# A change to a kernel

A Trainium2 kernel in Tile. Each change is traced through the code before it is run; then its result is given, and at the end why.

## The inputs

From the reference program:

~~~python
D_MODEL = 1024
BATCH = 1
SEQ = 1024
DEPTH = 1
D_MIX = D_MODEL
HGRN_WIDTH = D_MIX // 2
RET_WIDTH = D_MIX - HGRN_WIDTH
HGRN_HEADS = 4
HGRN_DK = HGRN_WIDTH // HGRN_HEADS
HGRN_DV = HGRN_WIDTH // HGRN_HEADS
RET_HEADS = 4
RET_DK = RET_WIDTH // RET_HEADS
RET_DV = RET_WIDTH // RET_HEADS
CHUNK = 64
ROPE_BASE = 10000.0
PROJ_SIZES = (HGRN_HEADS * HGRN_DK, HGRN_HEADS * HGRN_DK, HGRN_HEADS * HGRN_DV, HGRN_HEADS * HGRN_DV,
              RET_HEADS * RET_DK, RET_HEADS * RET_DK, RET_HEADS * RET_DV, RET_HEADS * RET_DV)
D_PROJ = sum(PROJ_SIZES)
N_GROUPS = 4
EXPERTS_PER_GROUP = 8
N_EXPERTS = N_GROUPS * EXPERTS_PER_GROUP
TOP_K = 2
D_EXPERT = D_MODEL // 2
MOE_BLOCK = 128
DEEPNORM_ALPHA = (2.0 * DEPTH) ** 0.25
DEEPNORM_BETA = (8.0 * DEPTH) ** -0.25
LN_EPS = 1e-5
kernel_name = "hymba_style_hgrn2_retention_hmoe_deepnorm_adaln"
~~~

The reference program's inputs, by name, type and shape:

~~~text
x: float32 [1, 1024, 1024]
c: float32 [1, 1024]
positions: int32 [1, 1024]
w_ada: float32 [1, 1024, 6144]
b_ada: float32 [1, 6144]
w_in: float32 [1, 1024, 4096]
w_out: float32 [1, 1024, 1024]
hgrn_lb: float32 [2, 512]
hgrn_norm_w: float32 [1, 512]
ret_norm_w: float32 [1, 512]
post_ln1_w: float32 [1, 1024]
post_ln1_b: float32 [1, 1024]
w_rg: float32 [1, 1024, 4]
b_rg: float32 [1, 4]
w_re: float32 [1, 1024, 32]
b_re: float32 [1, 32]
w_gate: float32 [1, 32, 1024, 512]
w_up: float32 [1, 32, 1024, 512]
w_down: float32 [1, 32, 512, 1024]
post_ln2_w: float32 [1, 1024]
post_ln2_b: float32 [1, 1024]
~~~

## The kernel

This version passes the check below. Parts that the changes do not touch are left out, as marked.

~~~python
import math
from contextlib import ExitStack
from itertools import zip_longest
import concourse.bass as bass
import concourse.tile as tile
from concourse import mybir
from concourse._compat import with_exitstack
from concourse.masks import make_identity
FT = mybir.dt.float32
FR = mybir.dt.float32r
BF = mybir.dt.bfloat16
I32 = mybir.dt.int32
AF = mybir.ActivationFunctionType
OP = mybir.AluOpType
AX = mybir.AxisListType
LNEXP = "natural_log_exp_and_others"
NSTAT = 3
# ... lines 18 to 20 left out
LOADS = ((24, 14), (10 ** 6, 11))
U0 = 9
# ... lines 23 to 30 left out
):
    nc = tc.nc
    T = x.shape[1]
    D = x.shape[2]
    NT = T // 128
    KT = D // 128
    NE = w_gate.shape[1]
    NG = 4
    EPG = NE // NG
# ... lines 40 to 44 left out
    consts = ctx.enter_context(tc.tile_pool(name="consts", bufs=1))
# ... lines 46 to 52 left out
    def pc(name="pc"):
        return psum.tile([128, 512], FT, name=name, tag="pc", bufs=4)
# ... lines 55 to 62 left out
    ident = consts.tile([128, 128], FT, name="ident")
# ... lines 64 to 67 left out
    pcol = consts.tile([128, 1], FT, name="pcol")
    nc.gpsimd.iota(pcol, pattern=[[0, 1]], base=0, channel_multiplier=1,
                   allow_small_or_imprecise_dtypes=True)
# ... lines 71 to 169 left out
    def x_norm(n):
# ... lines 171 to 173 left out
        t0, t1 = xv(n), xv(n + 1)
# ... lines 175 to 178 left out
    def split(raw, name, eng=nc.vector):
        hi, lo = stile(FR, name + "h"), stile(FR, name + "l")
        nc.scalar.activation(hi, raw, AF.Copy)
        eng.tensor_tensor(lo, raw, hi.bitcast(FT), op=OP.subtract)
        return hi, lo
# ... lines 184 to 216 left out
    def hX(half, a, kt):
        key = half, a, kt // 4
        if key not in hs_t:
# ... lines 220 to 222 left out
    with tc.tile_pool(name="pA", bufs=1) as pA:
# ... lines 224 to 311 left out
    with tc.tile_pool(name="pB", bufs=1) as pB:
        def t512(tag, bufs=1, dt=FT):
# ... lines 314 to 392 left out
        def hgrn_exp(u):
            h = u["hh"]
            s1, kp, qp = u["s1"], u["kp"], u["qp"]
# ... lines 396 to 560 left out
        def o_transposed(n, ot):
            for s in range(2):
                ps = pp()
                for j in range(4):
                    kt = 4 * s + j
                    src = ot[:, kt * 128:(kt + 1) * 128] if kt < 7 else ogl[:, n // 4, n % 4, :]
# ... lines 567 to 574 left out
        with tc.manual_schedule(engines={mybir.EngineType.Activation}):
            for n in range(17):
# ... lines 577 to 631 left out
                if n == 15:
                    oT.append(oT_tile(0))
                    ot0 = stile(FT, "ot0")[:, :D - 128]
                    nc.sync.dma_start(ot0, o_s[0][0:128, :D - 128])
                prev = u
    accx.close()
    lgp = ctx.enter_context(tc.tile_pool(name="lgp", bufs=1, reuse_waits="tile"))
    NV = NT * NE
    def rpl(name, shape, dt=FT):
        return lgp.tile(shape, dt, name=name)
    desc8 = rpl("desc8", [128, 8])
    trib = rpl("trib", [128, 128], BF)
    oneb = rpl("oneb", [128, 128], BF)
    iot = rpl("iot", [128, 128])
    iob = rpl("iob", [128, 128], BF)
    tok = rpl("tok", [128, NT, 2], BF)
    ROW = [rpl(f"row{i}", [128, NT, 128], BF) for i in range(2)]
# ... lines 649 to 651 left out
    def route_consts():
        nc.gpsimd.iota(desc8, pattern=[[-1, 8]], base=8, channel_multiplier=0, allow_small_or_imprecise_dtypes=True)
        nc.gpsimd.tensor_scalar(trib, jp, 0.0, None, op0=OP.is_gt)
        nc.gpsimd.memset(oneb, 1.0)
        nc.gpsimd.iota(iot, pattern=[[1, 128]], base=0, channel_multiplier=0, allow_small_or_imprecise_dtypes=True)
        nc.gpsimd.tensor_scalar(iob, iot, 0.0, None, op0=OP.add)
        nc.gpsimd.iota(tok[:, :, 0], pattern=[[128, NT]], base=-4096, channel_multiplier=0,
                       allow_small_or_imprecise_dtypes=True)
        nc.gpsimd.iota(tok[:, :, 1], pattern=[[0, NT]], base=0, channel_multiplier=1,
# ... lines 661 to 667 left out
    room = [(128,)] * NSTAT + [r for n, r in ROOM for _ in range(n)]
    singles = [o for o in range(NSTAT, NE) if len(room[o]) == 1]
    doubles = [o for o in range(NSTAT, NE) if len(room[o]) == 2]
    order = list(range(NSTAT)) + singles
    for j, o in enumerate(doubles):
        order.insert(NSTAT + DFIRST + DSTEP * j, o)
    xg1 = rpl("xg1", [128, D])
    eid = lgp.tile([1, NE], I32, name="eid")
    class Stream:
        def __init__(self):
            self.seq, self.at, self.raw, self.hl, self.reg = [], {}, [], [], {}
            for b in range(NE + 1):
                for m, p in ((0, b), (1, b), (2, b - 1)):
                    if 0 <= p < NE:
                        self.at[p, m] = len(self.seq)
                        self.seq += [(p, m, 0), (p, m, 1)]
        def load(self, k, dma=nc.sync):
            while len(self.raw) <= min(k, len(self.seq) - 1):
                b, m, i = self.seq[len(self.raw)]
                e = order[b]
                if e >= NSTAT:
                    if b not in self.reg:
                        self.reg[b] = nc.values_load(eid[0:1, e:e + 1], engines=[mybir.EngineType.SP],
                                                     min_val=0, max_val=NE - 1)
                    e = self.reg[b]
                raw = stile(FT, "mraw")
                dma.dma_start(raw, wstat[m][bass.ds(e, 1), :, i, :].rearrange("o p d -> (o p) d"))
                self.raw.append(raw)
        def split(self, k, eng=nc.vector):
# ... lines 697 to 703 stand in the diff
        def done(self, b, m, i):
            k = self.at[b, m] + i
            self.split(k + 1 + AHEAD)
            self.load(k + next(a for last, a in LOADS if k < last))
    stream = Stream()
    gates = [rpl("gate1", [128, NT]), rpl("gate2", [128, NT])]
    M = [rpl(f"M{i}", [128, NT, NG, EPG]) for i in range(2)]
    Ms = [m.rearrange("p c g i -> p c (g i)") for m in M]
    rk = rpl("rk", [128, NT, NE])
    cnt = rpl("cnt", [128, NE])
    gparts = rpl("gparts", [128, 2, NT, 3], BF)
    def gate_parts(r, dst, src):
        nc.vector.tensor_copy(dst[0], src)
        nc.vector.tensor_sub(r, src, dst[0])
# ... lines 718 to 720 left out
    def match(Pm, io, v, c0, c1):
        for c in range(c0, c1):
            nc.vector.tensor_scalar(Pm[:, c, :], io[:, :Pm.shape[2]], v[:, c], None, op0=OP.is_equal)
# ... lines 724 to 728 left out
    def gather(gix, xg):
        nc.gpsimd.indirect_dma_start(
            out=xg, out_offset=None, in_=h_s[:, :],
            in_offset=bass.IndirectOffsetOnAxis(ap=gix, axis=0),
            bounds_check=T - 1, oob_is_err=False)
    def table(dst, fact, o0, o1):
        for i in range(2):
            for c in range(NT):
                nc.tensor.matmul(dst, ROW[i][:, c, :], fact[i][:, c, :, o0:o1],
                                 start=(i + c == 0), stop=(i == 1 and c == NT - 1))
    def rank_of(c0, c1):
        cs = slice(c0, c1)
        n = c1 - c0
        tm = [pC.tile([128, n, NE], FT, name=f"tm{i}", tag=("pm", "rem")[i], bufs=1) for i in range(2)]
        for i in range(2):
            nc.vector.tensor_mul(tm[i], Ms[i][:, cs], rk[:, cs])
        for i in range(2):
            nc.vector.tensor_reduce(rank[i][:, cs], tm[i], axis=AX.X, op=OP.add)
        for i in range(2):
            row_of(i, cs)
        for i in range(2):
            facts_of(fact_s[i][:, cs], tok[:, cs], Ms[i][:, cs, :NSTAT])
    def row_of(i, cs):
        n = cs.stop - cs.start
        nc.vector.tensor_tensor(ROW[i][:, cs], iob[:, None, :].to_broadcast([128, n, 128]),
                                rank[i][:, cs].unsqueeze(2).to_broadcast([128, n, 128]), op=OP.is_equal)
    def facts_of(dst, src, m):
# ... lines 756 to 762 stand in the diff
    def bc(ap, k):
        return ap.unsqueeze(2).to_broadcast([128, ap.shape[1], k])
    def route_choice(c0, c1):
        n = c1 - c0
        cs = slice(c0, c1)
        def first_max(src, k, name):
            m = rtile(name + "m", [n])
            nc.vector.tensor_reduce(m, src, axis=AX.X, op=OP.max)
            oh = rtile(name + "oh", [n, k])
            nc.vector.tensor_tensor(oh, src, bc(m, k), op=OP.is_equal)
            nc.vector.tensor_mul(oh, oh, desc8[:, None, 8 - k:].to_broadcast([128, n, k]))
            km = rtile(name + "k", [n])
            nc.vector.tensor_reduce(km, oh, axis=AX.X, op=OP.max)
            nc.vector.tensor_tensor(oh, oh, bc(km, k), op=OP.is_equal)
            return m, oh
        gm, ohg = first_max(gl[:, cs], NG, "g")
        em = rtile("em", [n, NG, EPG])
        nc.vector.tensor_mul(em, el[:, cs], ohg.unsqueeze(3).to_broadcast([128, n, NG, EPG]))
        es = rtile("es", [n, EPG])
        nc.vector.tensor_reduce(es, em.rearrange("p c g i -> p c i g"), axis=AX.X, op=OP.add)
        nc.vector.tensor_sub(gd[:, cs], gl[:, cs], bc(gm, NG))
        v1, oh1 = first_max(es, EPG, "a")
        nc.vector.scalar_tensor_tensor(es, oh1, -1e30, es, op0=OP.mult, op1=OP.add)
        v2, oh2 = first_max(es, EPG, "b")
        for i, oh in enumerate((oh1, oh2)):
            for g in range(NG):
# ... lines 789 to 827 stand in the diff
        if c0 == 0:
            for j in range(n):
                w = (n - j) * NE
                nc.tensor.matmul(prk[:, j * NE:n * NE], oneb if j else trib,
                                 Mb[:, :n - j].rearrange("p c e -> p (c e)"), start=(j == 0), stop=(j == n - 1),
                                 skip_group_check=True)
        else:
            for g in range(n + 1):
                pg = prk[:, g * NE:(g + 1) * NE]
                if g < n:
                    nc.tensor.matmul(pg, trib, Mb[:, c0 + g], start=True, stop=False)
                for c in range(g):
                    nc.tensor.matmul(pg, oneb, Mb[:, c0 + c], start=(g == n and c == 0), stop=False)
                nc.tensor.matmul(pg, oneb, Mbs, start=False, stop=True)
        return prk[:, :n * NE].rearrange("p (c e) -> p c e", c=n), prk[:, n * NE:(n + 1) * NE]
    def route_keep(c0, c1, prk):
        nc.vector.tensor_copy(rk[:, c0:c1], prk[0])
        if c0:
            nc.vector.tensor_copy(cnt, prk[1])
    def route_gates():
        nc.scalar.activation(gd, gd, AF.Exp)
        nc.scalar.activation(ee, ee, AF.Exp)
        pst = rtile("pst", [NT])
        nc.vector.tensor_reduce(pst, gd, axis=AX.X, op=OP.add)
        nc.vector.reciprocal(pst, pst)
        den = rtile("den", [NT])
        nc.vector.tensor_scalar(den, ee, 1.0, None, op0=OP.add)
        nc.vector.reciprocal(den, den)
        nc.vector.tensor_mul(gates[0], pst, den)
        nc.vector.tensor_mul(gates[1], gates[0], ee)
        for i in range(2):
            gate_parts(rtile("gr", [NT]), [gparts[:, i, :, k] for k in range(3)], gates[i])
    scope = ExitStack()
    with tc.tile_pool(name="pC", bufs=1, reuse_waits="tile") as pC:
        loads = {}
        def c_load(n):
            dma = nc.sync if n < 2 else nc.gpsimd
            ot = None
            if n:
                ot = pC.tile([128, D - 128], FT, name="ot", tag="ot", bufs=2)
                dma.dma_start(ot, o_s[n // 4][(n % 4) * 128:(n % 4 + 1) * 128, :D - 128])
            xt = pC.tile([128, D], FT, name="xt", tag="xt", bufs=2)
# ... lines 870 to 875 left out
        nc.sync.dma_start(rows[1], bcast_row(post_ln1_w[0], D))
        nc.sync.dma_start(rows[2], bcast_row(post_ln1_b[0], D))
        nc.sync.dma_start(rows[3], bcast_row(mod_s[2], D))
        nc.sync.dma_start(rows[0], bcast_row(mod_s[1], D))
        nc.gpsimd.memset(xg1, 0.0)
        lg = pC.tile([128, NT, 36], FT, name="lg")
        wrt = pC.tile([128, KT, 36], FT, name="wrt")
        brt = pC.tile([128, 36], FT, name="brt")
# ... lines 884 to 887 left out
        gl = lg[:, :, 0:NG]
        el = lg[:, :, NG:].rearrange("p c (g i) -> p c g i", g=NG)
        Mb = pC.tile([128, NT, NE], BF, name="Mb")
        Mbs = pC.tile([128, NE], BF, name="Mbs")
        gd = pC.tile([128, NT, NG], FT, name="gd")
        ee = pC.tile([128, NT], FT, name="ee")
        fact_s = [pC.tile([128, NT, 2, NSTAT], BF, name=f"fact_s{i}") for i in range(2)]
        hl0 = pC.tile([128, 2, NSTAT], FT, name="hl0")
        oT.append(oT_tile(1))
# ... lines 897 to 901 left out
        def c_mm(n, xt, at, fill=()):
            bb = n % 2
            t = pC.tile([128, D], FT, name="t", tag="t", bufs=2)
            py = [pp(), pp()]
            todo = [(s, kt, wa, xa) for s in range(2) for kt in range(KT) for wa, xa in PASSES]
            if n == NT - 1:
                todo.sort(key=lambda r: r[1] // 2)
            cnt_ = [0, 0]
            for s, kt, wa, xa in todo:
                sl = slice(s * 512, (s + 1) * 512)
                nc.tensor.matmul(py[s], oT[bb][:, xa, kt, :], gout[kt // 2][wa][:, kt % 2, sl],
                                 start=(cnt_[s] == 0), stop=(cnt_[s] == 3 * KT - 1))
                cnt_[s] += 1
                if cnt_[s] == 3 * KT:
                    nc.vector.scalar_tensor_tensor(t[:, sl], xt[:, sl], ALPHA, py[s], op0=OP.mult, op1=OP.add)
                now = sum(cnt_)
                if now in at:
                    at[now]()
                if fill and now >= F0 and (now - F0) % FS == 0:
                    next(fill, None)
            for _ in fill:
                pass
            return t
        def c_st1(t):
            m1 = pC.tile([128, 2], FT, name="m1", tag="m1", bufs=2)
            r1 = pC.tile([128, 1], FT, name="r1", tag="r1", bufs=2)
            ln_stats(pC, t, m1)
            rstd_of(r1, m1[:, 1:2])
            return m1, r1
        def c_ln1(t, m1, r1):
            nc.vector.scalar_tensor_tensor(t, t, m1[:, 0:1], rows[1], op0=OP.subtract, op1=OP.mult)
            nc.vector.scalar_tensor_tensor(t, t, r1, rows[2], op0=OP.mult, op1=OP.add)
        def c_st2(t):
            m2 = pC.tile([128, 2], FT, name="m2", tag="m2", bufs=2)
            r2 = pC.tile([128, 1], FT, name="r2", tag="r2", bufs=2)
            ln_stats(pC, t, m2)
            rstd_of(r2, m2[:, 1:2])
            return m2, r2
        def h_store(n):
            nc.sync.dma_start(h_s[n * 128:(n + 1) * 128, :], h2t[n])
# ... lines 942 to 948 stand in the diff
                nmr2 = pC.tile([128, 1], FT, name="nmr2", tag="nmr2", bufs=2)
                nc.vector.scalar_tensor_tensor(nmr2, m2[:, 0:1], -1.0, r2, op0=OP.mult, op1=OP.mult)
                nc.scalar.activation(h2, t, AF.Identity, bias=nmr2, scale=r2)
                nc.gpsimd.tensor_tensor(h2, h2, rows[3], op=OP.mult)
                nc.gpsimd.tensor_tensor(h2, h2, rows[0], op=OP.add)
# ... lines 954 to 956 left out
        def ax_store(n):
            nc.sync.dma_start(ax_s[n * 128:(n + 1) * 128, :], xts[n])
        def c_ax(n, t):
            nc.scalar.activation(xts[n], t, AF.Copy, scale=ALPHA)
            if n < NT - 2:
                ax_store(n)
        def c_out(t):
            hT2 = pC.tile([128, KT, 128], FT, name="hT2", tag="hT2", bufs=1)
            for s in range(2):
                ps = pc()
                for j in range(4):
                    nc.tensor.transpose(ps[:, j * 128:(j + 1) * 128], t[:, 4 * s + j::KT], ident)
                nc.scalar.activation(hT2[:, 4 * s:4 * s + 4, :].rearrange("p k t -> p (k t)"), ps, AF.Copy)
            return hT2
        def c_logits(hT2):
            pl = pc()
            for kt in range(KT):
                if kt:
                    yield
                nc.tensor.matmul(pl[:, :36], hT2[:, kt, :], wrt[:, kt, :], start=(kt == 0), stop=(kt == KT - 1))
            return pl
        def c_lg1(n, pl, m1, r1):
            lg1a(n, pl, m1)
            lg1b(n, r1)
        def lg1a(n, pl, m1):
            nc.vector.scalar_tensor_tensor(lg[:, n, :], wsum[:, 3], m1[:, 0:1], pl[:, :36], op0=OP.mult, op1=OP.subtract)
        def lg1b(n, r1):
            nc.vector.scalar_tensor_tensor(lg[:, n, :], lg[:, n, :], r1, wsum[:, 2], op0=OP.mult, op1=OP.subtract)
        def c_lg2(n, m2, r2):
            lg2a(n, m2)
            lg2b(n, r2)
        def lg2a(n, m2):
            nc.vector.scalar_tensor_tensor(lg[:, n, :], wsum[:, 1], m2[:, 0:1], lg[:, n, :], op0=OP.mult, op1=OP.add)
        def lg2b(n, r2):
            nc.vector.scalar_tensor_tensor(lg[:, n, :], lg[:, n, :], r2, brt, op0=OP.mult, op1=OP.add)
        mcol = pC.tile([128, 4, KT], FT, name="mcol")
        for i, src in enumerate((mod_s[1], mod_s[2], post_ln1_b[0], post_ln1_w[0])):
            nc.sync.dma_start(mcol[:, i, :], src.rearrange("(p k) -> p k", k=KT))
        wsh = pC.tile([128, KT, 36], FT, name="wsh", tag="pm", bufs=1)
        wred = pC.tile([128, 4, 36], FT, name="wred", tag="rem", bufs=1)
        wsum = pC.tile([128, 4, 36], FT, name="wsum")
        nc.vector.tensor_scalar(mcol[:, 1, :], mcol[:, 1, :], -1.0, None, op0=OP.mult)
        for i in range(4):
            w = wrt if i % 2 else wsh
            nc.vector.tensor_mul(w, wrt, mcol[:, i, :].unsqueeze(2).to_broadcast([128, KT, 36]))
            nc.vector.tensor_reduce(wred[:, i, :], w.rearrange("p k e -> p e k"), axis=AX.X, op=OP.add)
        def w_sums():
            ps = pc()
            nc.tensor.matmul(ps[:, :144], ones, wred.rearrange("p i e -> p (i e)"), start=True, stop=True)
# ... lines 1006 to 1012 stand in the diff
            if n < NT - 1:
                c_ln1(us[n], *s1[n])
                s2[n] = c_st2(us[n])
                c_h2(n, us[n], *s2[n])
                c_ax(n, us[n])
        def logits(n):
            pl = yield from c_logits(hT[n])
            c_lg1(n, pl, *s1[n])
            c_lg2(n, *s2[n])
        for n in range(NT - 1):
            def ahead():
                xts[n + 1] = c_in(n + 1)
                if n + 2 < NT:
                    c_load(n + 2)
            at = {3 * KT: ahead}
            if n:
                at[U0] = lambda: outer(n - 1)
            if n == 1:
                w_sums()
            t = us[n] = c_mm(n, xts[n], at, logits(n - 1) if n else ())
            s1[n] = c_st1(t)
# ... lines 1034 to 1042 stand in the diff
        a, n = NT - 2, NT - 1
        pls = {}
        def drain(g):
            while True:
                try:
                    next(g)
# ... lines 1049 to 1088 stand in the diff
        table(pi0[:, :2 * NSTAT], fact_s, 0, NSTAT)
        nc.vector.tensor_copy(hl0.rearrange("p k o -> p (k o)"), pi0[:, :2 * NSTAT])
# ... lines 1091 to 1096 stand in the diff
    nc.sync.dma_start(g2row, bcast_row(mod_s[3], D))
    rtx = ctx.enter_context(ExitStack())
    rt = rtx.enter_context(tc.tile_pool(name="rt", bufs=1, reuse_waits="tile"))
    def rtl(name, shape, dt=FT):
        return rt.tile(shape, dt, name=name)
    xgb = [xg0, xg1]
    state = {"n": 0}
    def moe_gather(gix, gt, n, do=True):
        xg = xgb[state["n"] % 2][:n]
        state["n"] += 1
# ... lines 1107 to 1109 left out
    def moe_xT(B):
        n = B["n"]
        xT = pG.tile([128, 2, KT, 128], FR, name="xT", tag="xT", bufs=2)[:, :, :, :n]
        for s in range(2):
            ps = pp()
            for j in range(4):
                nc.tensor.transpose(ps[:, j * n:(j + 1) * n], B["xg"][:, 4 * s + j::KT], ident[:n, :n])
# ... lines 1117 to 1120 left out
        B["xT"] = xT
    def moe_gu(Bs, get, between=lambda: None, last=lambda: None):
        def products(m, B):
            ps = pp()[:B["n"]]
            n = 0
            for kt in range(KT):
                if kt % 4 == 0:
                    gv = [t.rearrange("p (k f) -> p k f", k=4) for t in get(m, kt // 4, False)]
                for wa, xa in PASSES:
                    nc.tensor.matmul(ps, B["xT"][:, xa, kt, :], gv[wa][:, kt % 4, :],
                                     start=(n == 0), stop=(n == 3 * KT - 1))
                    n += 1
                if kt == 3 and B is Bs[-1]:
                    get(m, 0, True)
            if m == 0:
                B["ac"] = pG.tile([128, 512], FT, name="ac", tag="ac", bufs=2)[:B["n"]]
                nc.scalar.activation(B["ac"], ps, AF.Silu)
            else:
                if B is Bs[-1]:
                    last()
                nc.vector.tensor_mul(B["ac"], B["ac"], ps)
        for B in Bs:
            products(0, B)
            if B is Bs[0]:
                between()
            if B is Bs[-1]:
                get(0, 1, True)
            products(1, B)
    def moe_aT(B):
# ... lines 1150 to 1156 stand in the diff
        B["aT"] = aTt
# ... lines 1158 to 1164 stand in the diff
                gv = [t.rearrange("p (k f) -> p k f", k=2) for t in get(2, i, False)]
                for s in range(2):
                    for ft in range(2):
                        for wa, xa in PASSES:
                            nc.tensor.matmul(py[s], aTt[:, xa, 2 * i + ft, :], gv[wa][:, ft, s * 512:(s + 1) * 512],
                                             start=(n[s] == 0), stop=(n[s] == 11))
                            n[s] += 1
                if i == 0 and B is Bs[-1]:
# ... lines 1173 to 1178 stand in the diff
            nc.gpsimd.indirect_dma_start(
                out=ax_s[:, :], out_offset=bass.IndirectOffsetOnAxis(ap=B["gix"][:, :1], axis=0),
                in_=y, in_offset=None, bounds_check=T - 1, oob_is_err=False, compute_op=OP.add)
            if B is Bs[-1]:
                get(2, 1, True)
    def slot_info(Pms, infos):
        pi = pc()
        for k, (Pm, inf) in enumerate(zip(Pms, infos)):
            slots(pi[:Pm.shape[2], :5], Pm, inf, k * NT, len(Pms) * NT)
        return pi
    flat = [(b, q) for b in range(NE) for q in range(len(room[order[b]]))]
    blocks = {}
    TWO = sorted(doubles)
    assert TWO == list(range(NSTAT, NSTAT + len(TWO))) and len(TWO) <= 3
    def fetch(t, do=True):
        if t >= len(flat):
            return
        b, q = flat[t]
        o = order[b]
        n = room[o][q]
        col = NE + TWO.index(o) if q else o
        blocks[b, q] = moe_gather(gixs[:n, col:col + 1], gats[:n, col:col + 1], n, do)
    def tiles_of(b):
        return [blocks[b, q] for q in range(len(room[order[b]]))]
# ... lines 1203 to 1228 stand in the diff
    NTW = len(TWO)
    def facts(pi, c0, o0, o1):
        w = o1 - o0
        v = [pi[:, k * w:(k + 1) * w] for k in range(5)]
        sc = rtl(f"sc{c0}", [128, 3, w])
        nc.vector.tensor_copy(sc[:, :2], pi[:, :2 * w].rearrange("p (k o) -> p k o", k=2))
        nc.vector.tensor_copy(sc[:, 2], v[2])
# ... lines 1236 to 1245 stand in the diff
            nc.vector.tensor_reduce(place[i], tmp[i], axis=AX.X, op=OP.add)
# ... lines 1247 to 1269 stand in the diff
    ost = rpl("ost", [128, NE])
    nov_i = rpl("nov_i", [128, 1], I32)
    jt = rpl("jt", [128, 1])
    def rest():
        size = [sum(r) for r in room]
        nc.vector.memset(cov, float(size[-1]))
        for o in range(NE - 1, 0, -1):
            if size[o] != size[o - 1]:
                nc.vector.tensor_scalar(nb, og_, float(o), float(size[o - 1] - size[o]), op0=OP.is_lt, op1=OP.mult)
                nc.vector.tensor_add(cov, cov, nb)
        nc.vector.tensor_sub(cnt, cnt, cov)
        nc.vector.tensor_scalar(nb, cnt, 0.0, None, op0=OP.is_gt)
        for q in range(1, NT - 1):
            nc.vector.scalar_tensor_tensor(nb, cnt, 128.0 * q, nb, op0=OP.is_gt, op1=OP.add)
        nc.vector.tensor_tensor_scan(oend, ones[:, :NE], nb, 0.0, op0=OP.mult, op1=OP.add)
        nc.vector.tensor_sub(ost, oend, nb)
        nc.vector.scalar_tensor_tensor(ost, ost, 128.0, cov, op0=OP.mult, op1=OP.subtract)
        nc.vector.tensor_copy(nov_i, oend[:, NE - 1:NE])
        nc.vector.memset(jt, 0.0)
    getw = [(lambda m, i, done, b=b: (stream.done if done else stream.use)(b, m, i)) for b in range(NE)]
    at = {f: t for t, f in enumerate(flat)}
    for b in range(NE):
# ... lines 1292 to 1317 stand in the diff
    lPm = [t.rearrange("p (c t) -> p c t", c=NT) for t in stile(BF, "lPm").rearrange("p (i d) -> i p d", i=2)]
    lr_ = [stile(FT, f"lraw{i}") for i in range(4)]
    axt = [stile(FT, f"axt{i}").rearrange("p (n d) -> p n d", n=2) for i in range(NT // 2)]
    for n in range(2):
        nc.sync.dma_start(lw[:, n, :], bcast_row((post_ln2_w, post_ln2_b)[n][0], D))
    nov = nc.values_load(nov_i[0:1, 0:1], min_val=0, max_val=40)
    with tc.For_i(0, nov, 1):
        codes, infov = [], []
        for i in range(2):
            tv = lr_[i][:, :NV].rearrange("p (c e) -> p c e", c=NT)
            r = pM.tile([128, NT], FT, name="lr", tag="lr", bufs=1)
            cd = pM.tile([128, NT], FT, name=f"cd{i}", tag=f"cd{i}", bufs=1)
            for dst, row, op in ((r, cov, OP.subtract), (cd, ost, OP.add)):
                nc.vector.tensor_tensor(tv, rk, row[:, None, :].to_broadcast([128, NT, NE]), op=op)
                nc.vector.tensor_mul(tv, tv, Ms[i])
                nc.vector.tensor_reduce(dst, tv, axis=AX.X, op=OP.add)
# ... lines 1334 to 1336 left out
            codes.append(cd.unsqueeze(2))
            iv = pM.tile([128, NT, 5], BF, name=f"iv{i}", tag=f"iv{i}", bufs=1)
            for k in range(2):
                nc.vector.tensor_copy(iv[:, :, k], tok[:, :, k])
            gate_parts(pM.tile([128, NT], FT, name="lgr", tag="lgr", bufs=1),
                       [iv[:, :, 2 + k] for k in range(3)], gates[i])
            infov.append(iv)
        le = causal[:, :NE]
        ej = pM.tile([128, 1], FT, name="ej", tag="ej", bufs=1)
        wix = pM.tile([128, 2], I32, name="wix", tag="wix", bufs=1)
        ioj = jp
        nc.vector.tensor_scalar(le, oend, jt, None, op0=OP.is_le)
        nc.vector.tensor_reduce(ej, le, axis=AX.X, op=OP.add)
        nc.vector.tensor_scalar(ej, ej, float(NE - 1), 128.0, op0=OP.min, op1=OP.mult)
        nc.vector.tensor_scalar(ej, ej, pcol, 2.0, op0=OP.add, op1=OP.mult)
        for i in range(2):
            nc.vector.tensor_scalar(wix[:, i:i + 1], ej, float(i), None, op0=OP.add)
        nc.vector.tensor_scalar(le[:, 0:1], jt, 128.0, None, op0=OP.mult)
        nc.vector.tensor_scalar(ioj, iot, le[:, 0:1], None, op0=OP.add)
# ... lines 1356 to 1359 left out
        sc = pM.tile([128, 8], FT, name="sc", tag="sc", bufs=1)
        gix = pM.tile([128, 1], I32, name="gix", tag="gix", bufs=1)
        gt = pM.tile([128, 1], FT, name="gt", tag="gt", bufs=1)
# ... lines 1363 to 1366 left out
        B = moe_gather(gix, gt, 128)
        def get(m, i, done):
# ... lines 1369 to 1372 left out
                nc.gpsimd.indirect_dma_start(
                    out=raw[:], out_offset=None, in_=wviews[m],
                    in_offset=bass.IndirectOffsetOnAxis(ap=wix[:, i:i + 1], axis=0))
                hi, lo = gl[2 * (k % 4)], gl[2 * (k % 4) + 1]
# ... lines 1377 to 1385 left out
    with tc.manual_schedule(engines={E.Activation, E.DVE, E.Pool, E.PE}):
# ... lines 1387 to 1390 left out
        def ln_a(n):
            t = axt[n // 2][:, n % 2, :]
            m1 = pM.tile([128, 2], FT, name="m1", tag="m1", bufs=4)
            r1 = pM.tile([128, 2], FT, name="r1", tag="r1", bufs=4)
# ... lines 1395 to 1437 left out
def kernel(**inputs):
# ... lines 1439 to 1445 left out
    for name in _INS:
        a = _np.ascontiguousarray(inputs[name])
        arrays[f"in_{name}_dram"] = a
        args.append(nc.dram_tensor(f"in_{name}_dram", a.shape, _mybir.dt.from_np(a.dtype), kind="ExternalInput").ap())
    args.append(nc.dram_tensor("out_0_dram", inputs["x"].shape, _mybir.dt.float32, kind="ExternalOutput").ap())
# ... lines 1451 to 1454 left out
~~~

## The check

Each version is built for the chip and then run in the instruction-level simulator with its race detector on. The run must end, and the outputs must be finite and agree with the reference within bounds. A version can fail by a data race, a semaphore race, a deadlock, NaN or inf, wrong values, a read of memory that it has not written, or a refusal by the build. The simulator fills memory that was never written with NaN and refuses most reads of bytes that still belong to an earlier tile. Tile gives a tile its slot at its first write; tiles of one tag take their slots in the order in which the code first writes them, while other ready work may be reordered; a deadlock over slots is found when the kernel is built.

## Change 1, to the kernel above

~~~diff
--- before.py
+++ after.py
@@ -697,7 +697,7 @@
             while len(self.hl) <= min(k, len(self.seq) - 1):
                 self.load(len(self.hl))
                 k1 = len(self.hl)
-                pool = self.seq[k1][1:] == (0, 0) or k1 == 6
+                pool = self.seq[k1][1:] == (0, 0) and self.seq[k1][0] > 1
                 self.hl.append(split(self.raw[k1], "gm", nc.gpsimd if pool else eng))
         def use(self, b, m, i):
             return self.hl[self.at[b, m] + i]
@@ -756,7 +756,7 @@
         shape = list(dst.shape)
         nc.vector.tensor_tensor(dst, m[:, :, None, :].to_broadcast(shape), src.unsqueeze(3).to_broadcast(shape),
                                 op=OP.mult)
-    NR = NT - 2
+    NR = NT - 3
     F0, FS = 25, 1
     def rtile(name, shape):
         return pC.tile([128] + shape, FT, name="r" + name, tag="r" + name, bufs=1)
@@ -789,39 +789,6 @@
                 nc.vector.tensor_mul(M[i][:, cs, g, :], oh, bc(ohg[:, :, g], EPG))
         nc.vector.tensor_add(Mb[:, cs], Ms[0][:, cs], Ms[1][:, cs])
         nc.vector.tensor_sub(ee[:, cs], v2, v1)
-    def choose(c):
-        def t1(name, shape):
-            return pC.tile([128] + shape, FT, name=f"r{name}{c}", tag=f"o{name}{c}", bufs=1)
-        def first_max(src, k, name):
-            m, km, oh = t1(name + "m", [1]), t1(name + "k", [1]), t1(name + "oh", [k])
-            nc.vector.tensor_reduce(m, src, axis=AX.X, op=OP.max)
-            yield
-            nc.vector.scalar_tensor_tensor(oh, src, m, desc8[:, 8 - k:], op0=OP.is_equal, op1=OP.mult)
-            yield
-            nc.vector.tensor_reduce(km, oh, axis=AX.X, op=OP.max)
-            yield
-            nc.vector.tensor_scalar(oh, oh, km, None, op0=OP.is_equal)
-            yield
-            return m, oh
-        gm, ohg = yield from first_max(gl[:, c], NG, "g")
-        em, es = t1("em", [NG, EPG]), t1("es", [EPG])
-        ob = ohg.unsqueeze(2).to_broadcast([128, NG, EPG])
-        nc.vector.tensor_mul(em, el[:, c], ob)
-        yield
-        nc.vector.tensor_reduce(es, em.rearrange("p g i -> p i g"), axis=AX.X, op=OP.add)
-        yield
-        v = []
-        for i in range(2):
-            m, oh = yield from first_max(es, EPG, "ab"[i])
-            if i == 0:
-                nc.vector.scalar_tensor_tensor(es, oh, -1e30, es, op0=OP.mult, op1=OP.add)
-            nc.vector.tensor_mul(M[i][:, c], oh[:, None, :].to_broadcast([128, NG, EPG]), ob)
-            yield
-            v.append(m)
-        nc.vector.tensor_add(Mb[:, c], Ms[0][:, c], Ms[1][:, c])
-        yield
-        nc.vector.tensor_scalar(gd[:, c], gl[:, c], gm, None, op0=OP.subtract)
-        nc.vector.tensor_sub(ee[:, c:c + 1], v[1], v[0])
     def route_rank(c0, c1):
         n = c1 - c0
         prk = pc()
@@ -942,7 +909,7 @@
         h2t = {}
         def c_h2(n, t, m2, r2):
             h2 = pC.tile([128, D], FT, name="h2", tag="h2", bufs=2)
-            if n < NT - 2:
+            if n > NT - 3:
                 nc.vector.scalar_tensor_tensor(h2, t, m2[:, 0:1], rows[3], op0=OP.subtract, op1=OP.mult)
                 nc.vector.scalar_tensor_tensor(h2, h2, r2, rows[0], op0=OP.mult, op1=OP.add)
             else:
@@ -1006,7 +973,7 @@
             nc.vector.tensor_copy(wsum.rearrange("p i e -> p (i e)"), ps[:, :144])
             nc.vector.tensor_add(brt, brt, wsum[:, 0])
         xts, h2s = {0: c_in(0)}, {}
-        stream.load(3)
+        stream.load(2)
         us, s1, s2, hT = {}, {}, {}, {}
         def outer(n):
             hT[n] = c_out(us[n])
@@ -1034,9 +1001,14 @@
             if n == 1:
                 route_consts()
             if n == 2:
-                stream.split(0, nc.gpsimd)
+                stream.split(0)
             if n == 3:
-                stream.load(4)
+                route_choice(0, 3)
+            if n == 4:
+                stream.split(1)
+                stream.load(3)
+            if n == 5:
+                route_choice(3, 5)
         stream.load(5)
         E = mybir.EngineType
         scope.enter_context(tc.manual_schedule(engines={E.Activation, E.DVE, E.Pool, E.PE, E.SP}))
@@ -1049,40 +1021,35 @@
                 except StopIteration as done:
                     return done.value
         stream.load(7)
-        us[n] = c_mm(n, xts[n], {U0: lambda: (outer(a), route_choice(0, NR))})
-        stream.split(2, nc.gpsimd)
-        stream.load(8)
+        prk0 = []
+        def ranks0():
+            outer(a)
+            prk0.append(route_rank(0, NR))
+            route_keep(0, NR, prk0[0])
+            rank_of(0, NR)
+        us[n] = c_mm(n, xts[n], {U0: ranks0}, logits(a))
         ax_store(a)
         h_store(a)
         stream.load(12)
-        pls[a] = drain(c_logits(hT[a]))
-        s1[n] = c_st1(us[n])
-        lg1a(a, pls[a], s1[a][0])
-        outer(n)
-        prk0 = route_rank(0, NR)
-        pls[n] = drain(c_logits(hT[n]))
-        t, (m1, r1) = us[n], s1[n]
+        t = us[n]
+        m1, r1 = s1[n] = c_st1(t)
+        hT[n] = c_out(t)
+        pl = drain(c_logits(hT[n]))
         nc.vector.scalar_tensor_tensor(t, t, m1[:, 0:1], rows[1], op0=OP.subtract, op1=OP.mult)
-        lg1b(a, s1[a][1])
         nc.vector.scalar_tensor_tensor(t, t, r1, rows[2], op0=OP.mult, op1=OP.add)
-        lg2a(a, s2[a][0])
         s2[n] = c_st2(t)
-        lg2b(a, s2[a][1])
+        lg1a(n, pl, m1)
+        lg1b(n, r1)
+        lg2a(n, s2[n][0])
+        lg2b(n, s2[n][1])
+        route_choice(NR, NT)
         with nc.allow_low_precision("counts of at most 8"):
             nc.vector.tensor_reduce(Mbs, Mb[:, :NR].rearrange("p c e -> p e c"), axis=AX.X, op=OP.add)
-        lg1a(n, pls[n], m1)
-        lg1b(n, r1)
-        lg2a(n, s2[n][0])
         c_h2(n, t, *s2[n])
-        lg2b(n, s2[n][1])
         c_ax(n, t)
         h_store(n)
         ax_store(n)
-        for _ in zip_longest(choose(a), choose(n)):
-            pass
-        route_keep(0, NR, prk0)
         prk1 = route_rank(NR, NT)
-        rank_of(0, NR)
         route_keep(NR, NT, prk1)
         rank_of(NR, NT)
         pi0 = pc()
@@ -1091,6 +1058,7 @@
         tokens_at(gixs[:, :NSTAT], hl0[:, 0], hl0[:, 1])
         gather(gixs[:, 0:1], xg0)
         gather(gixs[:, 1:2], xg1)
+        stream.split(2)
         route_gates()
     pG = ctx.enter_context(tc.tile_pool(name="pG", bufs=1, reuse_waits="tile"))
     g2row = pG.tile([128, D], FT, name="g2row", tag="g2row", bufs=1)
@@ -1150,7 +1118,7 @@
         ps, n = pc(), B["n"]
         for ft in range(4):
             nc.tensor.transpose(ps[:, ft * n:(ft + 1) * n], B["ac"][:, ft::4], ident[:n, :n])
-        aTt = pM.tile([128, 2, 4, 128], FR, name="aTt", tag="aTt", bufs=2)[:, :, :, :n]
+        aTt = pG.tile([128, 2, 4, 128], FR, name="aTt", tag="aTt", bufs=2)[:, :, :, :n]
         pv = ps[:, :4 * n].rearrange("p (k t) -> p k t", k=4)
         nc.scalar.activation(aTt[:, 0], pv, AF.Copy)
         nc.vector.tensor_sub(aTt[:, 1], pv, aTt[:, 0].bitcast(FT))
@@ -1158,7 +1126,6 @@
     def moe_down(Bs, get, ahead=lambda: None):
         for B in Bs:
             aTt = B["aT"]
-            y = pM.tile([128, D], FT, name="y", tag="y", bufs=2)[:B["n"]]
             py = [pc()[:B["n"]] for _ in range(2)]
             n = [0, 0]
             for i in range(2):
@@ -1173,6 +1140,7 @@
                     get(2, 0, True)
             if B is Bs[-1]:
                 ahead()
+            y = state["pM"].tile([128, D], FT, name="y", tag="y", bufs=2)[:B["n"]]
             for s in range(2):
                 sl = slice(s * 512, (s + 1) * 512)
                 nc.vector.scalar_tensor_tensor(y[:, sl], py[s], B["gt"], g2row[:B["n"], sl], op0=OP.mult, op1=OP.mult)
@@ -1203,26 +1171,33 @@
     def xT_of(t):
         if t < len(flat):
             moe_xT(blocks[flat[t]])
-            fetch(t + 2)
+            if t != 1:
+                fetch(t + 2)
     fetch(0, False)
     fetch(1, False)
-    stream.split(3, nc.gpsimd)
-    stream.load(13, nc.gpsimd)
-    key = rtl("key", [128, NE])
-    nc.vector.scalar_tensor_tensor(key, cnt, float(NE), iot[:, :NE], op0=OP.mult, op1=OP.subtract)
-    nc.vector.memset(key[:, :NSTAT], -float(NE))
-    more = rtl("more", [128, NE, NE], BF)
-    nc.vector.tensor_tensor(more, key[:, None, :].to_broadcast([128, NE, NE]),
-                            key.unsqueeze(2).to_broadcast([128, NE, NE]), op=OP.is_gt)
+    xT_of(0)
+    stream.split(3)
+    stream.load(13)
     og_ = rpl("og_", [128, NE])
-    nc.vector.tensor_reduce(og_, more, axis=AX.X, op=OP.add)
-    nc.vector.tensor_scalar(og_, og_, float(NSTAT), None, op0=OP.add)
-    nc.vector.tensor_copy(og_[:, :NSTAT], iot[:, :NSTAT])
-    os_ = rtl("os_", [128, NE])
-    nc.vector.tensor_mul(os_[:NE], og_[:NE], ident[:NE, :NE])
-    oc = rtl("oc", [128, 1])
-    nc.vector.tensor_reduce(oc[:NE], os_[:NE], axis=AX.X, op=OP.add)
-    nc.vector.tensor_scalar(os_[:NE], iot[:NE, :NE], oc[:NE], None, op0=OP.is_equal)
+    def places():
+        key = rtl("key", [128, NE])
+        nc.vector.scalar_tensor_tensor(key, cnt, float(NE), iot[:, :NE], op0=OP.mult, op1=OP.subtract)
+        nc.vector.memset(key[:, :NSTAT], -float(NE))
+        more = rtl("more", [128, NE, NE], BF)
+        nc.vector.tensor_tensor(more, key[:, None, :].to_broadcast([128, NE, NE]),
+                                key.unsqueeze(2).to_broadcast([128, NE, NE]), op=OP.is_gt)
+        nc.vector.tensor_reduce(og_, more, axis=AX.X, op=OP.add)
+    def order_of():
+        nc.vector.tensor_scalar(og_, og_, float(NSTAT), None, op0=OP.add)
+        nc.vector.tensor_copy(og_[:, :NSTAT], iot[:, :NSTAT])
+        os_ = rtl("os_", [128, NE])
+        nc.vector.tensor_mul(os_[:NE], og_[:NE], ident[:NE, :NE])
+        oc = rtl("oc", [128, 1])
+        nc.vector.tensor_reduce(oc[:NE], os_[:NE], axis=AX.X, op=OP.add)
+        nc.vector.tensor_scalar(os_[:NE], iot[:NE, :NE], oc[:NE], None, op0=OP.is_equal)
+        pe_ = pc()
+        nc.tensor.matmul(pe_[0:1, :NE], pcol[:NE], os_[:NE], start=True, stop=True)
+        nc.vector.tensor_copy(eid, pe_[0:1, :NE])
     place = [rtl(f"place{i}", [128, NT]) for i in range(2)]
     tmp = [rtl(f"tmp{i}", [128, NT, NE]) for i in range(2)]
     fact = [rtl(f"fact{i}", [128, NT, 5, NE], BF) for i in range(2)]
@@ -1236,10 +1211,7 @@
         tokens_at(gixs[:, c0:c0 + w], sc[:, 0], sc[:, 1])
         nc.vector.tensor_add(sc[:, 2], sc[:, 2], v[3])
         nc.vector.tensor_add(gats[:, c0:c0 + w], sc[:, 2], v[4])
-    def all_order():
-        pe_ = pc()
-        nc.tensor.matmul(pe_[0:1, :NE], pcol[:NE], os_[:NE], start=True, stop=True)
-        nc.vector.tensor_copy(eid, pe_[0:1, :NE])
+    def all_facts():
         for i in range(2):
             nc.vector.tensor_mul(tmp[i], Ms[i], og_[:, None, :].to_broadcast([128, NT, NE]))
         for i in range(2):
@@ -1247,23 +1219,22 @@
         for i in range(2):
             nc.vector.tensor_tensor(tmp[i], iot[:, None, :NE].to_broadcast([128, NT, NE]),
                                     place[i].unsqueeze(2).to_broadcast([128, NT, NE]), op=OP.is_equal)
+        for i in range(2):
+            facts_of(fact[i][:, :, 0:2], tok, tmp[i])
+        for i in range(2):
+            facts_of(fact[i][:, :, 2:5], gparts[:, i], tmp[i])
     def all_slots():
-        for i in range(2):
-            facts_of(fact[i][:, :, 0:2], tok, tmp[i])
-        for i in range(2):
-            facts_of(fact[i][:, :, 2:5], gparts[:, i], tmp[i])
         pi = pc()
         table(pi[:, :5 * NE], fact, 0, NE)
         facts(pi, 0, 0, NE)
-    def more_slots():
+    def more_rows():
         for i in range(2):
             nc.vector.tensor_scalar(rank[i], rank[i], -128.0, None, op0=OP.add)
             row_of(i, slice(0, NT))
+    def more_slots():
         pi = pc()
         table(pi[:, :5 * NTW], fact, NSTAT, NSTAT + NTW)
         facts(pi, NE, 0, NTW)
-    xT_of(0)
-    all_order()
     cov = rpl("cov", [128, NE])
     nb = rpl("nb", [128, NE])
     oend = rpl("oend", [128, NE])
@@ -1292,26 +1263,39 @@
         for B in tiles_of(b - 1) if b > 1 else []:
             moe_aT(B)
         def between():
-            if b == 0:
-                all_slots()
-            elif b == 1:
+            if b == 1:
                 moe_aT(blocks[0, 0])
+                all_facts()
             if (b, 1) in at:
                 xT_of(at[b, 1])
-        moe_gu(tiles_of(b), getw[b], between, more_slots if b == 0 else lambda: None)
+        def last():
+            if b == 0:
+                places()
+            elif b == 1:
+                all_slots()
+                fetch(3)
+        def ahead():
+            if b == 1:
+                more_slots()
+                rtx.close()
+                state["pM"] = ctx.enter_context(tc.tile_pool(name="pM", bufs=1, reuse_waits="tile"))
+            elif b == NE - 1:
+                moe_aT(blocks[b, 0])
+        moe_gu(tiles_of(b), getw[b], between, last)
         if b < NE - 1:
             xT_of(at[b + 1, 0])
         if b == 0:
-            rtx.close()
-            pM = ctx.enter_context(tc.tile_pool(name="pM", bufs=1, reuse_waits="tile"))
+            order_of()
             getw[0](1, 1, True)
         else:
+            if b == 1:
+                more_rows()
             if b == NE - 6:
                 rest()
             getw[b](1, 1, True)
-            moe_down(tiles_of(b - 1), getw[b - 1],
-                     (lambda: moe_aT(blocks[b, 0])) if b == NE - 1 else lambda: None)
+            moe_down(tiles_of(b - 1), getw[b - 1], ahead)
     moe_down(tiles_of(NE - 1), getw[NE - 1])
+    pM = state["pM"]
     scope.close()
     lw = stile(FT, "lw").rearrange("p (n d) -> p n d", n=2)
     gl = [stile(FR, f"gl{i}") for i in range(8)]
~~~

### Trace

Step 1. The hunks in order.
- `Stream.split`: Pool is chosen for (b>1, m=0, i=0); k1 == 6 is dropped. Stream tiles only.
- `NR` goes from 6 to 5 (NT=8). It sets the slices of `Mb`, `rk`, `ROW`, `fact_s`.
- `choose` is removed, with its `o...` tags.
- `c_h2`: n=6,7 on Vector, the others on Scalar and Pool; tags `h2`, `nmr2`.
- `stream.load(3)` becomes `load(2)`.
- Loop: split(0) on Vector, `route_choice(0,3)`, split(1), load(3), `route_choice(3,5)`.
- Tail: `ranks0` inside `c_mm(7)`, with `logits(a)` as fill; `route_choice(5,8)` afterwards; split(2) moved after the gathers.
- `aTt` moves to `pG`; `y` comes from `state["pM"]`, after `ahead`.
- `xT_of` skips the fetch at t=1. `all_order` and the inline code ahead of it, from `key` on, are split into `places`, `order_of`, `all_facts`; the write of `eid` moves into `order_of`.
- `more_slots` is split, with `more_rows` before it. The expert loop places all of these.

Step 2. Are the logits ready for each `route_choice`? `c_mm(3)` takes `logits(2)` and drains it, so chunks 0..2 are written before `route_choice(0,3)`. `c_mm(5)` drains `logits(4)`, which serves (3,5). `c_mm(6)` drains `logits(5)`, `c_mm(7)` drains `logits(6)`, and chunk 7 gets `lg1a` to `lg2b` before `route_choice(NR, NT)`. `desc8` comes from `route_consts` at n=1. Closed.

Step 3. Ranks. In `ranks0`, `route_rank(0,5)` writes 5·32=160 columns of one `pc` bank and reads `Mb` 0..4, written by n=5. The first matmul, `start=(j == 0)`, covers all 160 columns and the later ones accumulate on prefixes. `route_rank(5,8)` has n=3 and g=0..3: the trib group starts each of the first three, g=3 starts at c=0, and `Mbs` closes each. Each group ends before the next start clears the bank's bits, so no open sum is lost. `Mbs` sums `Mb[:, :5]`. Together 0..4 and 5..7 cover `rk`, `ROW` and `fact_s` before `table(pi0...)`. Correct.

Step 4. Does the fill in `c_mm(7)` see `hT[6]`? `at[9]` runs `outer(a)`, which sets `hT[6]` and `s2[6]`; the first `next(fill)` is at now=25. `hT2` has one buffer: `hT[5]` was last read in `c_mm(6)`, and `hT[7]` comes after the fill. PE order is nine products, transposes, rank matmuls, more products; Vector's `route_keep` waits only for the rank matmuls already issued. No cycle appears. Chunk 7's transposes are traced before the in-place `scalar_tensor_tensor(t, ...)`, so that overwrite waits on them.

Step 5. `c_h2` for n=0..5: t·r2 − m2·r2, times rows[3], plus rows[0], is the Vector form algebraically. All operands are in SBUF, so Pool is legal.

Step 6. Stream slots. At `load(12)` the live set is raws 2..12 (11) and pieces 0,1 (4), 15 tiles; split(2) raises it to 17 until raw 2 is free, and split(3) with load(13) ends at 10 raws and 8 pieces, 18, which the old order also reached. The size of the `stile` pool is left out. Nothing that frees a slot for `load(12)` is traced after it: `gout` is released by `c_mm(7)`.

Step 7. Gather buffers. Blocks alternate xg0, xg1. `xT_of(0)` fetches 2 into xg0 after its transposes. `xT_of(1)` no longer fetches; `last()` at b=1 does `fetch(3)` into xg1, after block 1's transposes at the end of b=0 and after `all_slots` wrote column 3 of `gixs`. `xT_of(2)` then fetches 4 into xg0. Block 2's index comes from the static columns of `tokens_at`. `gats` is written in `all_slots`, before `moe_down(tiles_of(0))`. Closed.

Step 8. `ROW` and pools. `all_slots` reads `ROW` in `last()` at b=1; `more_rows` rewrites it after that `moe_gu`; `more_slots` reads it in `ahead`; then `rtx.close()` and `pM` opens before the first `y`. The first `moe_aT` is at b=1 and now uses `pG`, already open. It adds 2·4 KiB to `pG`, while `rt` holds around 10 KiB, after which `pM` lacks those 8 KiB. The full sum cannot be formed.

Step 9. Who writes `eid` before its first read? The reader is `nc.values_load(eid[0:1, e:e + 1], ...)` in `Stream.load`, for any raw with `order[b] >= NSTAT`, thus b ≥ 3. The sequence is:
- b=0: (0,0),(0,1), indices 0..3
- b=1: (1,0),(1,1),(0,2), indices 4..9
- b=2: (2,0),(2,1),(1,2), indices 10..15
- b=3: (3,0,0) is index 16.

So the call that first reaches load(16) reads `eid`.

Step 10. Calls in b=0. Before the loop there is `stream.load(13)`. `LOADS = ((24, 14), ...)`, so `done` at k<24 loads k+14.
- `products(0, B)`, kt==3: `get(0,0,True)`, k=0, load(14).
- `get(0, 1, True)`: k=1, load(15).
- `products(1, B)`, kt==3: `get(1,0,True)`, k=at[0,1]=2, load(16). `len(raw)` is 16, so (3,0,0) is taken, `order[3]` ≥ 3, and `values_load` of `eid` is emitted.

`last()` with `places()` stands after that kt loop. `order_of()`, which holds `nc.vector.tensor_copy(eid, pe_[0:1, :NE])`, stands after the whole `moe_gu` and `xT_of(1)`. The read is therefore traced before the write.

Step 11. Does anything close this? The old code called `all_order()` ahead of the loop; that write is gone. Could dependency tracking still put the write first? It orders an access behind writes already traced; the later copy becomes a write after this read. `getw[0](1, 1, True)` after `order_of` is k=3, load(17), one step too late. No printed line initialises `eid`; a hidden initialisation would give wrong expert ids instead, and none is assumed. `eid` is its own tile in `lgp`, first written in `order_of`, so at the read it has no written contents, and perhaps no slot.

Step 12. Remaining places: `ahead` at b=31 still calls `moe_aT(blocks[b, 0])`; `pM = state["pM"]` is set before the dynamic loop. `rest()` at b=26 reads `og_`, finished by `order_of`. Nothing further.

Step 13. Weighing. The `eid` read depends on no timing: the trace fixes it before the only visible write. Space in `pG` is only a possibility. The forecast is a read of never-written memory, at the register load of the fourth expert's id, whether caught while building or in the simulator.

Verdict before the run: it reads memory that it has not written, or goes out of bounds (chance of passing: 5 in 100).

### Result

The version read memory that it had not written, or went out of bounds.

~~~text
RuntimeError: Attempt to read data for sbuf tensor eid_4628 (id: 484) accessed memory that's potentially conflicting with
  - g1row_4058 (line 619, id: 421)
~~~

## Trying a fix

Steps 9 to 11 found it: the message's read of `eid` (id 484) is load(16)'s `values_load`, traced before `order_of`. The unclaimed bytes still count as `g1row`'s, id 421, line 619. Loads through k=2 must stop at index 15; k=3 follows the write.

~~~diff
--- before.py
+++ after.py
@@ -19,5 +19,5 @@
 DFIRST, DSTEP = 5, 6
 AHEAD = 3
-LOADS = ((24, 14), (10 ** 6, 11))
+LOADS = ((3, 13), (24, 14), (10 ** 6, 11))
 U0 = 9
 NPE = 4
~~~

At k=0, 1, 2 the calls now reach 13, 14, 15, all in blocks 0 to 2, so no register is read. After `order_of`, k=3 reaches 17 as before and reads a written `eid`. Fewer raw tiles are live in between, so slots are not tighter. Left over is a hidden fault in the moved routing code or a race; the message likely came from the simulator, so space in `pG` probably fits. Chance of passing: 83 in 100.

The patched version passed the check.

The pass confirms that the read of `eid` was the fault and that the space in `pG` suffices in the build; the patched version was not run on a chip. It cures the fault: `values_load` now follows the write. What it gives up is one `done` call of look-ahead for each of loads 14, 15 and 16. "No register is read" also needs the `self.split(k + 1 + AHEAD)` in `done` to stay below index 16. With `AHEAD = 3`, printed in the patch's context, it reaches index 6 at k=2. The pass does not show which stage raised the message.

## Why change 1 failed

The rule that decides the case comes from the code and the message: the register load on SP needs a write of `eid` that is traced before it. In the passing kernel `all_order()` stood before the loop and protected the same load. A chip would be harmed too (not run): by the code nothing writes `eid` before SP reads it, so the weight address comes from leftover bytes.

The trace in hindsight. The forecast of the trace was right. Step 10 decided it, with steps 9 and 11; 14, 15, 16 and index 16 recount correctly.

Step 3 is wrong in "accumulate on prefixes" if it means the output: the later matmuls write `prk[:, j * NE:n * NE]`, suffixes of the 160 columns, and only the operand `Mb[:, :n - j]` is a prefix. The first matmul still covers all of them, so its closure stands.

Step 7 is unsupported in naming column 3 of `gixs`, though `all_slots` does write it. Block 3 uses column `order[3]`. The context of the patch prints `DFIRST, DSTEP = 5, 6`, so a first double would stand at place 8, and `order[3]` is the first single, `NSTAT + len(TWO)`. That is 3 only if there are no doubles, which rests on the left-out `ROOM`. `all_slots` writes all 32 columns, so its closure stands.

Step 6 rested on left-out lines for the `stile` pool and on a guess for the release of `gout`. Step 8 left the space total open.

The result settles step 11's doubts: no hidden initialisation covered the read, and the bytes had been another tile's. The patched version differs only in `LOADS`, so its pass answers the space doubt as far as the build goes.

To carry over. When the write of an index table moves later in a kernel with a prefetch stream, compute which call first reaches an entry that reads the table, look-ahead included, and check that the write is traced before that call.
